# A change to a kernel

A Trainium2 kernel in Tile. Each change is traced through the code before it is run; then its result is given, and at the end why.

## The inputs

From the reference program:

~~~python
D_MODEL = 1024
BATCH = 1
SEQ = 1024
DEPTH = 2
N_MIXERS = 2
N_ATTN_LAYERS = (DEPTH + 1) // 2
N_REC_LAYERS = DEPTH // 2
HEAD_DIM = 64
N_HEADS = D_MODEL // HEAD_DIM
N_KV_HEADS = 2
GROUP = N_HEADS // N_KV_HEADS
ATTN_WIDTH = N_HEADS * HEAD_DIM
KV_WIDTH = N_KV_HEADS * HEAD_DIM
ATTN_IN = 2 * ATTN_WIDTH + 2 * KV_WIDTH
WINDOW = 128
ATTN_BLOCK = 128
ROPE_THETA = 500000.0
ROPE_DIM = HEAD_DIM // 4
REC_HEADS = 8
REC_KEY_DIM = 128
REC_VALUE_DIM = D_MODEL // REC_HEADS
FORGET_DIM = REC_HEADS * REC_KEY_DIM
REC_WIDTH = REC_HEADS * REC_VALUE_DIM
REC_IN = 2 * FORGET_DIM + 2 * REC_WIDTH
REC_CHUNK = 32
NORM_EPS = 1e-6
kernel_name = "hybrid_swa_sink_hgrn2_interleaved"
_drawn_inputs = setup_inputs
def setup_inputs(seed: int = 0) -> dict:
    key = jax.random.key(seed)
    ks = jax.random.split(key, 16)
    f32 = jnp.float32
    x = jax.random.normal(ks[0], (BATCH, SEQ, D_MODEL), f32)
    offsets = jax.random.randint(ks[1], (BATCH, 1), 0, 4096, dtype=jnp.int32)
    positions = offsets + jnp.arange(SEQ, dtype=jnp.int32)[None, :]
    pre_norm_w = 1.0 + 0.02 * jax.random.normal(ks[2], (DEPTH, D_MODEL), f32)
    post_norm_w = 1.0 + 0.02 * jax.random.normal(ks[3], (DEPTH, D_MODEL), f32)
    attn_w_in = jax.random.normal(ks[4], (N_ATTN_LAYERS, D_MODEL, ATTN_IN), f32) * D_MODEL ** -0.5
    attn_b_in = 0.02 * jax.random.normal(ks[5], (N_ATTN_LAYERS, ATTN_IN), f32)
    attn_sinks = 0.5 * jax.random.normal(ks[6], (N_ATTN_LAYERS, N_HEADS), f32)
    attn_w_out = jax.random.normal(ks[7], (N_ATTN_LAYERS, ATTN_WIDTH, D_MODEL), f32) * ATTN_WIDTH ** -0.5
    attn_b_out = 0.02 * jax.random.normal(ks[8], (N_ATTN_LAYERS, D_MODEL), f32)
    rec_w_in = jax.random.normal(ks[9], (N_REC_LAYERS, D_MODEL, REC_IN), f32) * D_MODEL ** -0.5
    rec_lb_logits = 0.5 * jax.random.normal(ks[10], (DEPTH, FORGET_DIM), f32)
    rec_gnorm_w = 1.0 + 0.02 * jax.random.normal(ks[11], (N_REC_LAYERS, REC_VALUE_DIM), f32)
    rec_w_out = jax.random.normal(ks[12], (N_REC_LAYERS, REC_WIDTH, D_MODEL), f32) * REC_WIDTH ** -0.5
    return {"x": x, "positions": positions, "pre_norm_w": pre_norm_w, "post_norm_w": post_norm_w,
            "attn_w_in": attn_w_in, "attn_b_in": attn_b_in, "attn_sinks": attn_sinks,
            "attn_w_out": attn_w_out, "attn_b_out": attn_b_out, "rec_w_in": rec_w_in,
            "rec_lb_logits": rec_lb_logits, "rec_gnorm_w": rec_gnorm_w, "rec_w_out": rec_w_out}
def setup_inputs(seed=0):
    import zlib
    import numpy as np
    out = dict(_drawn_inputs(seed))
    spreads = {}
    factors = {'post_norm_w': 2.861, 'attn_sinks': 5.794, 'rec_gnorm_w': 4.678}
    for name, (base, spread) in spreads.items():
        noise = np.random.default_rng([zlib.crc32(name.encode()), seed]).standard_normal(out[name].shape)
        drawn = base * np.exp(spread * noise) if base else spread * noise
        out[name] = __import__('jax').numpy.asarray(drawn.astype(out[name].dtype))
    for name, factor in factors.items():
        out[name] = (out[name] * factor).astype(out[name].dtype)
    return out
~~~

## The kernel

This version passes the check below. Parts that the changes do not touch are left out, as marked.

~~~python
import numpy as np
import concourse.bass as bass
from concourse import mybir
F32 = mybir.dt.float32
F32R = mybir.dt.float32r
BF16 = mybir.dt.bfloat16
I32 = mybir.dt.int32
U8 = mybir.dt.uint8
AF = mybir.ActivationFunctionType
ALU = mybir.AluOpType
AX = mybir.AxisListType
PSUM = bass.MemoryType.PSUM
DRAM = bass.MemoryType.DRAM
P = 128
T = 1024
D = 1024
# ... lines 17 to 55 left out
def emit(tc, I, out):
# ... lines 57 to 65 left out
    with top:
# ... lines 67 to 69 left out
        dp = top.enter_context(tc.tile_pool(name="dram", bufs=1, space=DRAM))
# ... lines 71 to 74 left out
        tz, td, sd = [[dp.tile([4 * P, 512], F32, name=f"{n}{i}") for i in range(4)] for n in ("tz", "td", "sd")]
# ... lines 76 to 85 left out
        def hp():
            return tc.high_priority(offset=HP)
# ... lines 88 to 91 left out
        QZ, QO = (100, 108, 104, 112), (120, 128, 116, 124)
        SRC, INTO, E = [I["w"][i] for i in range(100)], {}, {}
        def entries(name, src, into=None):
            E[name] = len(SRC)
            for k in range(4):
                if into is not None:
                    INTO[len(SRC)] = (k, *into)
                SRC.append(I["w"][src + k] if isinstance(src, int) else src[k * P:(k + 1) * P, :])
        for e in (("z1", QZ[0]), ("zS3", sd[0], (1, 1)), ("z7", tz[0]), ("zS2", sd[1], (0, 2)), ("z6", tz[1]), ("z4", tz[2]),
                  ("zS1", sd[2], (1, 3)), ("z5", tz[3]), ("zS4", sd[3], (0, 4)), ("z3", QZ[3]), ("z2", QZ[2]),
                  ("o1", QO[0]), ("o7", td[0]), ("o6", td[1]), ("o4", td[2]), ("o5", td[3]), ("o3", QO[3]), ("o2", QO[2])):
# ... lines 103 to 105 left out
        W = {"phase": 0, "pos": 0, "bank": 0, "plan": [], "split": 0, "fetch": 0, "left": {}, "place": {}, "dmas": {}, "split_ins": {}, "free": list(zip(whi, wlo))}
# ... lines 107 to 126 left out
        def advance(end=NS):
            while W["split"] < end:
# ... lines 129 to 142 left out
                with ExitStack() if W["plan"] else hp():
# ... lines 144 to 169 left out
        def mm(shape=(P, 512), tag="mm"):
            if W["plan"]:
# ... lines 172 to 174 left out
        def product(ps, k, stat, mov, first=0, last=NK - 1):
            (sh, sl), (mh, ml) = stat, mov
            for i, (a, b) in enumerate(((sh, mh), (sh, ml), (sl, mh))):
                W["mm"] = pe.matmul(ps, a, b, start=(k == first and i == 0), stop=(k == last and i == 2),
                                    skip_group_check=first is None)
            W["pos"] += 1
            while W["plan"] and W["plan"][0][0] <= W["pos"]:
                W["plan"].pop(0)[1]()
        def later(d, f, block=99):
            W["plan"].append((W["pos"] + d, f, block))
            W["plan"].sort(key=lambda e: e[0])
# ... lines 186 to 193 left out
        def proj_nat(first, t, c0=0, c1=512, tag="mm"):
            ps = mm((P, c1 - c0), tag)
            c = slice((t % 4) * P, (t % 4 + 1) * P)
# ... lines 197 to 209 left out
        def row_rstd(pool, xt, junk=None):
            if junk is None:
# ... lines 212 to 215 left out
        def norm_rows(pool, xt, hn, r=None):
            v.tensor_scalar(hn, xt, row_rstd(pool, xt) if r is None else r, None, op0=ALU.mult)
# ... lines 218 to 233 left out
        def xt_load(dst, k, half):
            sy.dma_start(dst[:, k, :], I["xt"][k * P:(k + 1) * P, half * 512:(half + 1) * 512])
# ... lines 236 to 246 left out
        def rope_tables(sp, cosT, sinT, cosK, tK):
# ... lines 248 to 252 left out
            def neg_frac(x):
                t = t1 if x is t0 else t1[:, 0, :]
# ... lines 255 to 279 left out
            def tables(half):
                cs = slice(half * 512, (half + 1) * 512)
# ... lines 282 to 284 left out
            def key_rows(half):
                cs = slice(half * 512, (half + 1) * 512)
                nc.gpsimd.tensor_scalar(cosK[:, cs], cosT[:, cs], cst[:, C_MK:C_MK + 1], cst[:, C_MK + 1:C_MK + 2],
                                        op0=ALU.mult, op1=ALU.add)
            def for_keys():
                m32 = sp.tile([P, M_L], I32, name="m32")
                nc.sync.dma_start(m32, I["msk"][:, :M_L])
# ... lines 292 to 299 left out
        def layer0():
# ... lines 301 to 314 left out
            def scaled(ps, half, t=None):
                if half:
                    return ps
                if t is None:
# ... lines 319 to 323 left out
            def q_unit(g, ct, half, ps=None, at=None, sc=None):
                if ps is None:
                    ps = proj_feat(q_first(g, ct), half)
                with hp():
                    b = bias(2 + 4 * g + ct)
                    cs = slice(half * 512, (half + 1) * 512)
                    if sc is None:
                        sc = scaled(ps, half)
                    ps = sc
                    if at is None:
# ... lines 334 to 337 left out
                    hs = slice(8 * g, 8 * g + 8)
                    own = lambda x: ql if ql is not None else x.bitcast(F32R)
                    if ct == 0:
                        qf = qp.tile([P, 512], F32, tag="th", bufs=3, name="qf") if half else ps
                        tB = qp.tile([P, 512], F32, tag="th", bufs=3, name="qtB")
                        nc.scalar.activation(qf, ps, AF.Identity, bias=b)
                        for o, i in ((0, 64), (64, 0)):
                            v.tensor_tensor(tB[o:o + 64], qf[i:i + 64], sinT[o:o + 64, cs], op=ALU.mult)
                        v.tensor_tensor(qf, qf, cosT[:, cs], op=ALU.mult)
                        v.tensor_tensor(qf, qf, tB, op=ALU.add)
                        nc.scalar.activation(qh, qf, AF.Copy)
                        ql = own(qf)
                        v.tensor_tensor(ql, qf, qh.bitcast(F32), op=ALU.subtract)
# ... lines 351 to 359 left out
            with pool("start", "right") as sp:
# ... lines 361 to 370 left out
                def x_load(j, half):
                    t = half * 4 + j
                    sy.dma_start(rows[half][j], I["x"][t * P:(t + 1) * P, :])
# ... lines 374 to 391 left out
                with tc.high_priority(offset=1000):
# ... lines 393 to 458 left out
                def k_unit(half):
                    cs = slice(half * 512, (half + 1) * 512)
# ... lines 461 to 466 left out
                    for o in range(4):
                        s1, s2 = slice(32 * o, 32 * o + 8), slice(32 * (o ^ 1), 32 * (o ^ 1) + 8)
                        s3 = slice(64 * (o % 2), 64 * (o % 2) + 8)
# ... lines 470 to 483 left out
                def v_unit(half, ps=None, sc=None):
                    if ps is None:
                        ps = proj_feat(0, half)
                    with hp():
                        ps = scaled(ps, half) if sc is None else sc
# ... lines 489 to 529 left out
            with pool("att", "right") as ap:
# ... lines 531 to 558 left out
                def scores(g, b, par):
# ... lines 560 to 571 left out
                    for hp in range(2):
# ... lines 573 to 577 left out
                        dst = sm[:, hp * 2:hp * 2 + 2, :P]
                        if b > 0:
                            nc.scalar.activation(dst, ps[:, :, 64:64 + P], AF.Copy)
                        src = ps[:, :, :nkk].rearrange("p i (u c) -> p i u c", c=64)[:, :, ::-3 if b else -1, :]
                        mk = msk[:, :P] if b else msk[:, P:]
                        v.copy_predicated(dst.rearrange("p i (u c) -> p i u c", c=64),
# ... lines 584 to 596 left out
                def turned(g, b, par):
# ... lines 598 to 606 left out
                    for l, src in enumerate((pTh, pTl)):
                        if b > 0:
                            r = slice(64 - 64 * l, 128 - 64 * l)
                            nc.gpsimd.affine_select(mY[r, :, :64], src[64:, :, :64].bitcast(F32), [[0, 4], [-1, 64]],
                                                    ALU.is_gt, 0.0, base=0, channel_multiplier=1)
                        r = slice(64 * l, 64 * l + 64)
# ... lines 613 to 649 left out
                def at_once(f, *a):
                    with tc.high_priority(offset=2000):
# ... lines 652 to 659 left out
                def g_split(half, p0=0, p1=8):
                    assert half or not any(e[2] < 8 + 4 for e in W["plan"])
# ... lines 662 to 674 left out
                while W["plan"]:
                    W["plan"].pop(0)[1]()
# ... lines 677 to 681 left out
        def out0_consts(ka):
            bout = [ka.tile([P, 512], F32, tag="qh", bufs=2, name=f"bout{i}") for i in range(2)]
            for i in range(2):
                nc.sync.dma_start(bout[i], I["bc"][0:1, i * 512:(i + 1) * 512].to_broadcast([P, 512]))
# ... lines 686 to 697 left out
        def output0(o, fp, vo1):
            a21 = {}
            def sums(k, half, pt, scale):
                a1, a2 = vo1[:, k % 4, :], vo1[:, 4 + k % 4, :]
                r = slice(k % 4 * P, k % 4 * P + P)
# ... lines 703 to 717 left out
            nc.sync.dma_start(wpost, I["bc"][1:2, :].to_broadcast([P, D]))
# ... lines 719 to 722 left out
            def row(t):
# ... lines 724 to 727 left out
                nc.sync.dma_start(xr, I["x"][t * P:(t + 1) * P, :])
                xn = xns[t] = fp.tile([P, D], F32, tag="xn", bufs=2, name="xn")
                for i, yh in enumerate((o["y"][t], y)):
                    cs = slice(i * 512, (i + 1) * 512)
# ... lines 732 to 749 left out
        def mixer1(fast, vo, rp, p1z):
            def i_unit(c, t):
                ps = proj_nat(52 if c == 0 else 76, t)
                nc.scalar.activation(vo[c][:, t, :], ps, AF.Copy)
            m32 = rp.tile([P, M_N - M_L], I32, tag="S", name="m32")
            nc.sync.dma_start(m32, I["msk"][:, M_L:])
            msk = rp.tile([P, M_N - M_L], U8, name="msk")
# ... lines 757 to 759 left out
            def qf_unit(h, isf, half):
                ps = proj_feat(60 + 4 * h + 2 * isf + 8 * (h // 4), half)
                cs = slice(half * 512, (half + 1) * 512)
                if (h, isf) not in qfk:
                    if isf and fast:
                        qfk[h, 1] = Fs[h % 2]
                    else:
                        qfk[h, isf] = rp.tile([P, T], F32, tag="qf"[isf], bufs=2 if isf else nb3, name="qf")
                dst = qfk[h, isf][:, cs]
                if not isf:
                    sg = rp.tile([P, 512], F32, tag="sg", bufs=2, name="sg")
                    nc.scalar.activation(sg, ps, AF.Sigmoid)
                    v.tensor_tensor(dst, ps, sg, op=ALU.mult)
                else:
                    if (h, 2) not in qfk:
                        qfk[h, 2] = rp.tile([P, T], F32, tag="k", bufs=nb3, name="kk")
                    kk = qfk[h, 2][:, cs]
                    lb, ol = lbt[:, 1, h:h + 1], lbt[:, 0, h:h + 1]
                    nc.scalar.activation(dst, ps, AF.Sigmoid)
                    nc.scalar.activation(kk, ps, AF.Sigmoid, scale=-1.0)
                    nc.gpsimd.tensor_scalar(dst, dst, ol, lb, op0=ALU.mult, op1=ALU.add)
                    nc.gpsimd.tensor_scalar(kk, kk, ol, 1.0, op0=ALU.mult, op1=ALU.mult)
            def scores_tree(X, F, Y):
                sc = rp.tile([P, 8, P], F32, tag="sc", bufs=2, name="sc")
                for b4 in range(2):
                    ps = pp.tile([P, 4, P], F32, tag="s", name="pss")
                    for i in range(4):
                        cs = slice((b4 * 4 + i) * P, (b4 * 4 + i + 1) * P)
# ... lines 788 to 792 left out
                for l in range(7):
# ... lines 794 to 798 left out
                    for c in range(8):
                        bs = slice(c * (64 // n), (c + 1) * (64 // n))
                        nc.tensor.matmul(ps[:, c, :], Y[:, c * P:(c + 1) * P], Xv[:, bs, 1, :], start=True, stop=True)
                    dst = sc.rearrange("p c (b two n) -> p c b two n", two=2, n=n)[:, :, :, 1, :]
                    mk = msk[:, 64 * l:64 * (l + 1)].rearrange("p (b n) -> p b n", n=n)
                    v.copy_predicated(dst, mk.unsqueeze(1).to_broadcast([P, 8, 64 // n, n]),
# ... lines 805 to 809 left out
                    nt = rp.tile([P, nb], F32, tag=f"tot{l}", name="tot")
# ... lines 811 to 813 left out
            if fast:
                scs = [rp.tile([P, 8, P], F32, name=f"sc{i}") for i in range(2)]
                F1 = rp.tile([P, T], F32, name="F1")
                E1 = rp.tile([P, T], F32, name="E1")
                Fs = [rp.tile([P, T + 16], F32, name=f"gate{i}") for i in range(2)]
                def zeros():
# ... lines 820 to 822 left out
            def scores_block(h, Q, F, K):
# ... lines 824 to 826 left out
                U = rp.tile([P, T], F32, tag="U", name="U")
                V = rp.tile([P, T], F32, tag="V", name="V")
# ... lines 829 to 834 left out
                tt = rp.tile([P, 6, 32], F32, tag="tt", bufs=2, name="tt")
# ... lines 836 to 846 left out
                nc.gpsimd.tensor_copy(M2[:, :, 1, :], Q2[:, :, 1, :])
                nc.gpsimd.tensor_copy(N2[:, :, 0, :], K2[:, :, 0, :])
                v.tensor_tensor(N2[:, :, 1, :], K2[:, :, 1, :], r2, op=ALU.mult)
                v.tensor_tensor(Q2[:, :, 1, :], Q2[:, :, 1, :], e1, op=ALU.mult)
                nc.gpsimd.tensor_tensor(K2[:, :, 0, :], K2[:, :, 0, :], e2, op=ALU.mult)
                X, Y = Q, K
                ps = pp.tile([P, 8, 32], F32, tag="s", name="psd")
                for c in range(8):
                    for o in range(0, P, 32):
                        cs = slice(c * P + o, c * P + o + 32)
                        nc.tensor.matmul(ps[o:o + 32, c, :], V[:, cs], U[:, cs], start=True, stop=True)
                for o in range(0, P, 32):
                    r = slice(o, o + 32)
                    mk = msk[r, M_D - M_L + o:M_D - M_L + o + 32]
                    v.copy_predicated(sc[r, :, r], mk.unsqueeze(1).to_broadcast([32, 8, 32]), ps[r])
                ps = pp.tile([P, 4, 32], F32, tag="s", name="pss")
                for c in range(8):
                    for j in range(2):
                        o, q = c * P + 64 * j, 64 * j + 32 * (c % 2)
                        nc.tensor.matmul(ps[q:q + 32, c // 2, :], Y[:, o:o + 32], X[:, o + 32:o + 64], start=True, stop=True)
                for o in (0, 64):
                    for q in range(2):
                        nc.scalar.activation(sc[o:o + 32, q::2, o + 32:o + 64], ps[o + 32 * q:o + 32 * q + 32], AF.Copy)
                for n, tot in ((32, t32), (64, t64)):
                    Xv, Yv = blk(X, n), blk(Y, n)
                    nb = T // (2 * n)
                    tv = tot.rearrange("p (b two) -> p b two", two=2)
                    v.tensor_tensor(Xv[:, :, 1, :], Xv[:, :, 1, :], tv[:, :, 0:1].to_broadcast([P, nb, n]), op=ALU.mult)
                    nc.gpsimd.tensor_tensor(Yv[:, :, 0, :], Yv[:, :, 0, :], tv[:, :, 1:2].to_broadcast([P, nb, n]),
                                            op=ALU.mult)
                    if n == 32:
                        ps = pp.tile([P, 4, 64], F32, tag="s", name="psq")
                        for c in range(8):
                            for o in (0, 32):
                                q = 64 * (c % 2) + o
                                nc.tensor.matmul(ps[q:q + 32, c // 2, :], Y[:, c * P + o:c * P + o + 32],
                                                 X[:, c * P + 64:(c + 1) * P], start=True, stop=True)
                        for q in range(2):
                            nc.scalar.activation(sc[:64, q::2, 64:], ps[64 * q:64 * q + 64], AF.Copy)
                return sc, X, Y, t128
            def rec(h):
                vt = vo[h // 4]
                hc = slice((h % 4) * P, (h % 4 + 1) * P)
                ins = (qfk[h, 0], qfk[h, 1], qfk[h, 2])
                sc, X, Y, tot = scores_block(h, *ins) if fast else scores_tree(*ins)
                yn = rp.tile([P, 8, P], F32, tag="yn", name="yn")
                S = rp.tile([P, 8, P], F32, tag="S", name="S")
                for b4 in range(2):
                    pt = pp.tile([P, 4, P], F32, tag="t", name="pst")
                    for i in range(4):
                        c = b4 * 4 + i
                        nc.tensor.transpose(pt[:, i, :], Y[:, c * P:(c + 1) * P], ident)
                    nc.scalar.activation(yn[:, b4 * 4:b4 * 4 + 4, :], pt, AF.Copy)
                    pk = pp.tile([P, 4, P], F32, tag="o", name="psk")
                    for i in range(4):
                        c = b4 * 4 + i
                        if c < 7:
                            nc.tensor.matmul(pk[:, i, :], yn[:, c, :], vt[:, c, hc], start=True, stop=True)
                    for i in range(4):
                        c = b4 * 4 + i
                        if c == 0:
                            v.tensor_copy(S[:, 1, :], pk[:, 0, :])
                        elif c < 7:
                            v.scalar_tensor_tensor(S[:, c + 1, :], S[:, c, :], tot[:, c:c + 1], pk[:, i, :],
                                                   op0=ALU.mult, op1=ALU.add)
                ss = rp.tile([P, 8], F32, tag="oss", bufs=2, name="oss")
                for b4 in range(2):
                    po = pp.tile([P, 4, P], F32, tag="o", name="pso")
                    for i in range(4):
                        c = b4 * 4 + i
                        nc.tensor.matmul(po[:, i, :], sc[:, c, :], vt[:, c, hc], start=True, stop=(c == 0))
                        if c > 0:
                            nc.tensor.matmul(po[:, i, :], X[:, c * P:(c + 1) * P], S[:, c, :], start=False, stop=True)
                    for i in range(4):
                        jk = rp.tile([P, P], F32, tag="jk", name="jk")
                        nc.scalar.activation(jk, po[:, i, :], AF.Square, scale=P ** -0.5,
                                             accum_out=ss[:, b4 * 4 + i:b4 * 4 + i + 1])
                    r = rstd_of(rp, ss[:, b4 * 4:b4 * 4 + 4], 4)
                    v.tensor_tensor(vt[:, b4 * 4:b4 * 4 + 4, hc], po, r.unsqueeze(2).to_broadcast([P, 4, P]), op=ALU.mult)
            QF = [(0, 0), (1, 0), (0, 1), (1, 1)]
# ... lines 927 to 957 stand in the diff
                return [F1, E1] + [a.rearrange("p a b -> p (a b)") for a in scs]
            return [rp.tile([P, D], F32, tag="sc", bufs=2, name="xr") for i in range(2)]
        def next_phase():
            W["phase"] += 1
            advance()
        def part(ps, left, e, t, more, cols=(0, 512)):
            c = slice(t * P, (t + 1) * P)
            for k in range(4):
                hi, lo = left[k]
                product(ps, k, (hi[:, c], lo[:, c]), weight(E[e], k, *cols), None if more else 0, 3)
                used(E[e] + k)
        def quad(k0, half):
            return [act[k0 + k, half] for k in range(4)]
        def first_part(t, dst):
            ps = mm()
            part(ps, quad(0, 0), "z1", t, False)
            nc.scalar.activation(dst, ps, AF.Copy)
        def final1(vo, fp, p1z, spare):
            def pair(tag, bufs=1):
                x = fp.tile([P, 2, 512], F32, tag=tag, bufs=bufs, name="pair")
                return [x[:, i, :] for i in range(2)]
            (z3, u30), (u31, u32), (u33, p10), (p11, p12) = (pair(t, 3) for t in ("q", "k", "q", "k"))
            p13 = spare.pop()[:, :512]
            wpost = fp.tile([P, D], F32, tag="q", bufs=3, name="wpost1")
            xrb = [fp.tile([P, D], F32, tag="k", bufs=3, name="xr")] + spare
            p1z.append(z3)
            u3, p1 = [u30, u31, u32, u33], [p10, p11, p12, p13]
            sgs = [fp.tile([P, 512], F32, tag="sg", bufs=2, name="sg") for i in range(2)]
            ssall = fp.tile([P, 2, 9], F32, name="ssall")
            af = {(k, 1): x for ks, t in (((0, 1), "U"), ((2, 3), "V"), ((4, 5), "yn"), ((6, 7), "S")) for k, x in zip(ks, pair(t))}
            af.update({(k, 0): vo[k // 4][:, 4 + k % 4, :] for k in range(NK)})
            a11, a21, a12, a22 = ([af[k0 + k, half] for k in range(4)] for k0, half in ((4, 0), (4, 1), (0, 0), (0, 1)))
            def split(pair, x):
                nc.scalar.activation(pair[0], x, AF.Copy)
                v.tensor_tensor(pair[1], x, pair[0].bitcast(F32), op=ALU.subtract)
            def turned(half, ks):
                for k in ks:
                    pt = pp.tile([P, 512], F32, tag="to"[k % 2], name="pst")
                    for j in range(4):
                        nc.tensor.transpose(pt[:, j * P:(j + 1) * P],
                                            vo[k // 4][:, half * 4 + j, (k % 4) * P:(k % 4 + 1) * P], ident)
                    nc.scalar.activation(af[k, half], pt, AF.Copy, scale=cst[:, C_GN:C_GN + 1])
            def row_part(c, t, y, x, ss):
                jk = sgs[t % 2]
                nc.scalar.activation(jk, y, AF.Square, scale=D ** -0.5, accum_out=ss)
                v.tensor_tensor(x, y, wpost[:, c * 512:(c + 1) * 512], op=ALU.mult)
            def add_eps(ss, eps):
                nc.gpsimd.tensor_scalar(ss, ss, eps, 1.0, op0=ALU.add, op1=ALU.mult)
            xrs = {}
            def x_rows(t):
                xrs[t] = xrb[t % len(xrb)]
                nc.sync.dma_start(xrs[t], x1d[t * P:(t + 1) * P, :])
            def finish(t, ss, eps, y0, y1):
                r = rstd_of(fp, ss, 1, eps)
                xr = xrs[t]
                for i, yh in enumerate((y0, y1)):
                    cs = slice(i * 512, (i + 1) * 512)
                    v.scalar_tensor_tensor(xr[:, cs], yh, r, xr[:, cs], op0=ALU.mult, op1=ALU.add)
# ... lines 1016 to 1022 stand in the diff
            for t in range(4):
                ps = mm()
                part(ps, quad(0, 1), "z7", t, False)
                nc.scalar.activation(u3[t], ps, AF.Copy)
            next_phase()
            for t in range(4):
                ps = mm()
                part(ps, quad(0, 0), "z6", t, False)
                v.tensor_tensor(p1[t], ps, p1z[t], op=ALU.add)
                v.tensor_tensor(u3[t], u3[t], p1[t], op=ALU.add)
            next_phase()
            for t in range(4):
                ps = mm(tag="to"[t % 2])
                part(ps, quad(4, 1), "z4", t, False)
                sg = sgs[t % 2]
                v.tensor_tensor(sg, ps, u3[t], op=ALU.add)
                gate(0, 4 + t, sg)
            p53 = []
            for t in range(4):
                p53.append(mm(tag=banks[t]))
                part(p53[t], quad(0, 1), "z5", t, False)
                v.tensor_tensor(u3[t], p53[t], u3[t], op=ALU.add)
                gate(1, 4 + t, u3[t])
                if t > 1:
                    turned(1, (2 * t - 4, 2 * t - 3))
            for t in range(4):
                part(p53[t], quad(0, 0), "z3", t, True)
                v.tensor_tensor(p1[t], p53[t], p1[t], op=ALU.add)
                gate(1, t, p1[t])
                if t > 1:
                    turned(1, (2 * t, 2 * t + 1))
            for t in range(4):
                ps = mm(tag="to"[t % 2])
                part(ps, quad(4, 0), "z2", t, False)
                v.tensor_tensor(p1z[t], ps, p1z[t], op=ALU.add)
                gate(0, t, p1z[t])
                if t in (1, 2):
                    turned(0, (2 * t + 2, 2 * t + 3))
                    for k in (2 * t - 2, 2 * t - 1):
                        split(act[4 + k, 1], a11[k])
                        v.tensor_tensor(a11[k], a11[k], a21[k], op=ALU.subtract)
                        split(act[k, 1], a11[k])
            nc.sync.dma_start(wpost, I["bc"][2:3, :].to_broadcast([P, D]))
            p12 = []
            for t in range(4):
                p12.append(mm(tag=banks[t]))
                part(p12[t], quad(4, 1), "o1", t, False)
                nc.scalar.activation(p1[t], p12[t], AF.Copy)
                v.tensor_tensor(a11[t], a22[t], a11[t], op=ALU.subtract)
                split(act[t, 0], a11[t])
                if t in (1, 2):
                    turned(0, (2 * t - 2, 2 * t - 1))
            for t in range(4):
                ps = mm(tag="to"[t % 2])
                part(ps, quad(0, 1), "o7", t, False)
                nc.scalar.activation(u3[t], ps, AF.Copy)
                split(act[4 + t, 0], a22[t])
                v.tensor_tensor(a21[t], a21[t], a22[t], op=ALU.add)
                split(act[4 + t, 1], a21[t])
            for t in range(4):
                ps = mm(tag="to"[t % 2])
                part(ps, quad(0, 0), "o6", t, False)
                v.tensor_tensor(p1[t], ps, p1[t], op=ALU.add)
                v.tensor_tensor(u3[t], u3[t], p1[t], op=ALU.add)
                v.tensor_tensor(a11[t], a12[t], a11[t], op=ALU.subtract)
                split(act[t, 1], a11[t])
            for t in range(4):
                ps = mm(tag="to"[t % 2])
                part(ps, quad(4, 0), "o4", t, False)
                x_rows(4 + t)
                v.tensor_tensor(a22[t], ps, u3[t], op=ALU.add)
                ss = ssall[:, 0, 4 + t:5 + t]
                row_part(0, 4 + t, a22[t], a22[t], ss)
                add_eps(ss, EPS)
                split(act[t, 0], a12[t])
            p53 = []
            for t in range(4):
                p53.append(mm(tag="to"[t % 2]))
                part(p53[t], quad(4, 1), "o5", t, False)
                v.tensor_tensor(u3[t], p53[t], u3[t], op=ALU.add)
# ... lines 1103 to 1117 left out
        def network(fast):
            keep, oc = layer0()
            with pool("vo", "left") as vp:
                vo = [o0.rearrange("p a (b c) -> p (a b) c", b=2), vp.tile([P, 8, 512], F32, name="vo1")]
                with pool("fin0", "right") as fp:
                    output0(oc, fp, vo[1])
                keep.close()
                with pool("p1z", "right") as zp:
                    p1z = [zp.tile([P, 512], F32, name=f"p1z{t}") for t in range(3)]
                    with pool("rec", "left") as rp:
                        final1(vo, rp, p1z, mixer1(fast, vo, rp, p1z))
        nc.scalar.dma_start(cst[:, C_INV:], I["cst"])
        nc.scalar.dma_start(pos, I["pos"].unsqueeze(0).to_broadcast([8, 16, 64]))
        o0v = o0.rearrange("p a (b c) -> p (a b) c", b=2)
        xt_load(o0v, 0, 0)
        for f in FIRST[:2]:
            nc.sync.dma_start(wraw[f], I["w"][f])
        for k in range(1, 4):
            xt_load(o0v, k, 0)
        for f in FIRST[2:]:
            nc.sync.dma_start(wraw[f], I["w"][f])
# ... lines 1139 to 1153 left out
        def arm(fast):
            W.update(phase=0, split=0, fetch=NR, left={}, place={}, free=list(zip(whi, wlo)))
            network(fast)
# ... lines 1157 to 1160 left out
def host_arrays(x, positions, pre_norm_w, post_norm_w, attn_w_in, attn_b_in, attn_sinks, attn_w_out, attn_b_out,
# ... lines 1162 to 1171 left out
    def qf(h0):
        return slots_feat(np.concatenate([wr[:, s + h * P:s + (h + 1) * P] for h in range(h0, h0 + 4) for s in (0, 1024)],
                                         axis=1))
    w = np.concatenate([slots_feat(wa[:, c0:c1]) for c0, c1 in ((128, 256), (384, 768), (256, 384), (0, 128), (768, 1280),
                                                        (1792, 2304), (1280, 1792))]
                       + [slots(np.asarray(attn_w_out)[0]), slots(wr[:, 2048:2560]), qf(0), slots(wr[:, 2560:3072]),
                          qf(4), slots(wr[:, 3072:]), slots(np.asarray(rec_w_out)[0])], axis=0)
    cst = np.zeros((P, C_N), f)
# ... lines 1180 to 1187 left out
    msk = np.zeros((P, M_N), np.int32)
# ... lines 1189 to 1205 left out
def kernel(**inputs):
# ... lines 1207 to 1211 left out
    I = {k: nc.dram_tensor(f"in_{k}", a.shape, mybir.dt.from_np(a.dtype), kind="ExternalInput").ap()
         for k, a in arrays.items()}
    out = nc.dram_tensor("out_0_dram", (T, D), F32, kind="ExternalOutput").ap()
    with tile.TileContext(nc, schedule_with_timeline_sim=True) as tc:
        emit(tc, I, out)
    r = run_bass_kernel_spmd(nc, [{f"in_{k}": a for k, a in arrays.items()}], core_ids=[0])
    return r.results[0]["out_0_dram"].reshape(1, T, D)
~~~

## The check

Each version is built for the chip and then run in the instruction-level simulator with its race detector on. The run must end, and the outputs must be finite and agree with the reference within bounds. A version can fail by a data race, a semaphore race, a deadlock, NaN or inf, wrong values, a read of memory that it has not written, or a refusal by the build. The simulator fills memory that was never written with NaN and refuses most reads of bytes that still belong to an earlier tile. Tile gives a tile its slot at its first write; tiles of one tag take their slots in the order in which the code first writes them, while other ready work may be reordered; a deadlock over slots is found when the kernel is built.

## Change 1, to the kernel above

~~~diff
--- before.py
+++ after.py
@@ -927,31 +927,36 @@
             qf = lambda h: [lambda u=u: qf_unit(h, *u) for u in QF]
             iu = lambda c: [lambda t=t: i_unit(c, t) for t in range(8)]
             def weight_sums(k, quarters, dst, neg):
-                b = [rp.tile([P, 2, 512], F32, tag=t, name="bq") for t in ("yn", "S")]
-                b11, b21, b12, b22 = (x[:, i, :] for x in b for i in range(2))
-                for q, x in zip(quarters, (b11, b12, b21, b22)):
-                    nc.sync.dma_start(x, I["w"][q + k])
+                b11, b12, b22 = p1z
+                for q, x in zip(quarters, (b11, b12, None, b22)):
+                    if x is not None:
+                        nc.sync.dma_start(x, I["w"][q + k])
                 if neg:
                     v.tensor_tensor(b22, b12, b22, op=ALU.subtract)
                 else:
                     v.tensor_tensor(b22, b22, b12, op=ALU.subtract)
                 v.tensor_tensor(b12, b12, b11, op=ALU.subtract)
                 v.tensor_tensor(b11, b11, b22, op=ALU.subtract if neg else ALU.add)
+                r = slice(k * P, (k + 1) * P)
+                for d, x in ((3, b12), (0, b22), (1, b11)):
+                    nc.sync.dma_start(dst[d][r], x)
+                b21 = b12
+                nc.sync.dma_start(b21, I["w"][quarters[2] + k])
                 v.tensor_tensor(b21, b21, b11, op=ALU.subtract)
-                for d, x in zip(dst, (b22, b11, b21, b12)):
-                    nc.sync.dma_start(d[k * P:(k + 1) * P, :], x)
+                nc.sync.dma_start(dst[2][r], b21)
             rc = lambda h: [lambda: rec(h)]
-            def with_sums(units, *a):
-                ws = [lambda k=k: weight_sums(k, *a) for k in range(4)]
-                return units[:1] + ws[:1] + units[1:3] + ws[1:2] + units[3:5] + ws[2:3] + units[5:7] + ws[3:] + units[7:]
+            wz, wo = ([lambda k=k: weight_sums(k, q, d, n) for k in range(4)] for q, d, n in ((QZ, tz, True), (QO, td, False)))
+            def ahead(h):
+                with tc.high_priority(offset=1200):
+                    rec(h)
             def first_parts():
                 next_phase()
                 for t in range(3):
                     first_part(t, p1z[t])
-            plan = iu(0)
-            wo = [lambda k=k: weight_sums(k, QO, td, False) for k in range(4)]
-            plan = plan[:1] + wo[:1] + plan[1:3] + wo[1:2] + plan[3:5] + wo[2:3] + plan[5:7] + wo[3:] + plan[7:] + qf(0) + ([zeros] if fast else []) + qf(1) + rc(0) + qf(2) + rc(1) + qf(3) + rc(2) + with_sums(iu(1), QZ, tz, True) + rc(3)
-            plan += qf(4) + qf(5) + rc(4) + qf(6) + rc(5) + qf(7) + rc(6) + [first_parts] + rc(7)
+            i1 = iu(1)
+            plan = iu(0) + qf(0) + ([zeros] if fast else []) + qf(1) + wz[:1] + rc(0) + qf(2) + wz[1:2] + rc(1) + qf(3) + wz[2:3]
+            plan += rc(2) + i1[:4] + wz[3:] + i1[4:] + wo[:1] + rc(3) + qf(4) + wo[1:2] + qf(5) + wo[2:3] + rc(4) + qf(6)
+            plan += wo[3:] + rc(5) + qf(7) + [lambda: ahead(6), first_parts, lambda: ahead(7)]
             for u in plan:
                 u()
             if fast:
@@ -1016,7 +1021,7 @@
                     nc.sync.dma_start(out[t * P:(t + 1) * P, cs], xr[:, cs])
             def gate(c, t, z):
                 nc.scalar.activation(z, z, AF.Silu)
-                nc.gpsimd.tensor_tensor(vo[c][:, t, :], vo[c][:, t, :], z, op=ALU.mult)
+                v.tensor_tensor(vo[c][:, t, :], vo[c][:, t, :], z, op=ALU.mult)
             banks = ["mm", "mm", "s", "s"]
             first_part(3, p1z[3])
             next_phase()
~~~

### Trace

1. Inventory of the diff, in order.
 - `weight_sums`: the two [P,2,512] tiles of tags "yn" and "S" go. The three p1z tiles [P,512] are used instead, with the third quarter (q2) loaded later into b12's tile. Stores go to `dst[3]`, `dst[0]`, `dst[1]`, then `dst[2]`.
 - `with_sums` goes. The joint `wz, wo` line and `ahead` (priority offset 1200 around `rec`) arrive.
 - The plan is rebuilt: tz sums are spread from before rec(0) into iu(1), td sums from before rec(3) to before rec(5), and rec(6) and rec(7) are raised.
 - `gate`: the multiply moves from GpSimd to VectorE.

2. Values in `weight_sums`. Before, the quarters (q0,q1,q2,q3) went to b11,b12,b21,b22. The new zip `(b11, b12, None, b22)` keeps q3 in b22 and skips q2. For neg: b22 = q1−q3, b12 = q1−q0, b11 = q0−b22. Without neg: b22 = q3−q1, b12 = q1−q0, b11 = q0+b22. The last line is q2 − b11 with the new b11, as before. Destinations before: d0=b22, d1=b11, d2=b21, d3=b12. The new triples `(3, b12), (0, b22), (1, b11)` and `dst[2][r]` give the same map. Values agree.

3. Does the reload of b12 destroy data that is still needed? `b21 = b12` is followed by a DMA into the tile whose old contents the `dst[3]` store reads. The Trainium skill says that two DMAs on one queue are not ordered by that queue and that a completion-semaphore wait is needed. The store is a traced reader of a pool tile and the load a traced writer of it, so the framework emits the write-after-read wait. Every DVE read of old b12 (the b22 line and its own update) is also a tracked access. The subtraction waits on the load, and the final store on the subtraction. For k=1, loads into b11 and b22 wait on k=0's stores to `dst[1]` and `dst[0]`, and b12 on the `dst[2]` store. At k=3 the same chain holds.

4. Is p1z of the right length and free at each call? `p1z = [... for t in range(3)]` is built before `mixer1` is called. `p1z.append(z3)` stands in `final1`, whose arguments, `mixer1(...)` included, are evaluated first. All eight calls therefore unpack three entries. `first_parts` writes `p1z[0..2]` after `wo[3:]` in the plan, so its ScalarE copies come after the last stores in program order and get waits. No live z1 partial exists during the sums.

5. First write of p1z is now earlier, before rec(0). It lies in the "right" pool region opened after fin0 ends and `keep.close()`. Could that be a circular wait? The earlier tiles' releases depend on layer 0 and `output0` work only, all earlier in the code; none of it needs a tz or td row. The wait runs in one direction and ends.

6. Are tz and td rows complete before a weight fetch is written in the code? Entry numbers: z1=100, zS3=104, z7=108, zS2=112, z6=116, z4=120, zS1=124, z5=128, zS4=132, z3=136, z2=140, o1=144, o7=148. tz is first read at 108, td at 148. `wz[3]` now comes after i1[:4], where slots 76..83 are in use; formerly the last tz sum came after seven units of the same eight slots. That is no later, so tz is no worse off. td moved from iu(0) (slots 52..59) to just after qf(6). Head 6 uses 60+24+8=92 to 95, so a fetch would have to run 52 entries ahead to meet 148. At 2 KiB per partition per entry that is about 104 KiB of raw buffers beside hi/lo pairs. The fetch lines are left out, so the depth is not fixed here, but the distance exceeds anything the printed code suggests. DRAM tiles are tracked, so a read later in the code waits for its store.

7. Order of recurrences and projections. Old: qf0, qf1, rc0, qf2, rc1, qf3, rc2, iu1, rc3, qf4, qf5, rc4, qf6, rc5, qf7, rc6, first_parts, rc7. New, without sums: identical. The rings "q", "f", "k" and the fixed `Fs[h % 2]` see the same sequence; e.g. qf(7) rewrites `Fs[1]` after rec(5) has read it. Slot order `76..83` then 84 for the weights is also unchanged.

8. Can the raised priority cause a slot cycle or race? rec(6) and rec(7) use the single-buffered "U", "V", "yn", "S" and PSUM tags "s", "t", "o". Tiles of one tag are first written in code order, so rec(5) obtains its tiles before rec(6) on every tag. rec(7) needs no first_parts result, and `first_part` uses "mm" by `mm()`'s default tag. rec contains no `product`, so no weight split falls under the offset. Data dependencies still hold whatever the priority; rec(6) follows qf(6) by its tiles. The cycle does not form.

9. Removing the "yn"/"S" uses: [P,2,512] and [P,8,P] are both 4096 bytes per partition, and rec still declares those tags, so the pool sizes stay. p1z is unchanged in size.

10. `gate` on VectorE: `vo[c][:, t, :]` and z (sgs, u3, p1 or p1z) are all SBUF fp32, 128 partitions from 0, so both inputs start in the same quadrant; the Trainium skill ties the two-input hang to different quadrants. In-place same-address output is elementwise. The preceding Silu on ScalarE and the later transposes in `turned` are tracked. Legal.

11. Operand forms: `dst[d][r]` is a row slice of a [512,512] DRAM tile, [128,512], equal to the tile; `I["w"][q + k]` matches, being loaded into wraw in the same form.

12. Weighing: no certain fault was found. The riskiest access is the q2 load over b12 while its store may be in flight, closed by the tracked tile dependency; next is the later td production, closed by 52 entries of distance, with the fetch depth left out. A build deadlock from priorities remains a small possibility. The forecast is that the version passes.

Verdict before the run: it passes the check (chance of passing: 86 in 100).

### Result

The version produced NaN or inf.

~~~text
NonfiniteError: tz0_72 has 65536 nan elements, 100%
~~~

## Trying a fix

The message counts 65536 nan elements, 100%, in `tz0_72`. That is 128 by 512, one `z7` weight block of `tz[0]`. The inner lambdas on the `wz, wo = (...)` line bind only `k=k`; `q`, `d` and `n` stay variables of the outer generator. Unpacking runs that generator through its second triple before the plan calls any lambda, so all eight calls use `QO, td, False`. The four `wz` calls write `td`, and `tz` is never written. The store map of step 2 and the placement of step 6 hold only for calls given the right arguments. The change set this off by replacing `with_sums`, whose `*a` was fixed per call. A repair can freeze each triple when its lambda is made; defaults do so without moving any sum. Other printed lambdas in the plan bind their loop names or use function arguments.

~~~diff
--- before.py
+++ after.py
@@ -946,5 +946,6 @@
                 nc.sync.dma_start(dst[2][r], b21)
             rc = lambda h: [lambda: rec(h)]
-            wz, wo = ([lambda k=k: weight_sums(k, q, d, n) for k in range(4)] for q, d, n in ((QZ, tz, True), (QO, td, False)))
+            wz, wo = ([lambda k=k, q=q, d=d, n=n: weight_sums(k, q, d, n) for k in range(4)]
+                      for q, d, n in ((QZ, tz, True), (QO, td, False)))
             def ahead(h):
                 with tc.high_priority(offset=1200):
~~~

The four `wz` calls now read `QZ` and fill all rows of the four `tz` tiles, the last after `i1[:4]`; the `wo` calls still fill `td`. Tile and store counts stay the same, so no space is added. The DMA over `b12` is a tracked access. Remaining risks are a fetch of `td` written before `wo[3:]`, whose depth is left out, and an ordering trouble from `ahead`, which the NaN may have hidden. Passing is likely. Chance of passing: 87 in 100.

The patched version passed the check.

The pass confirms the cause and the cure: the eight calls keep their own triples, and each `tz` and `td` row gets its store. It adds no ordering of its own and gives up nothing of the change. It does not show what the patched version does on a chip, where it was not run. One detail in the cause is loose: `lambda: ahead(6)` and `lambda: ahead(7)` take literals, neither a bound loop name nor a function argument. They are safe, and no other place needs mending.

## Why change 1 failed

The rule comes from the code's language, Python: a lambda looks up an enclosing variable when it is called, not when it is made. Before the change, `with_sums` received its arguments through a call of its own, and the `wo` list named `QO, td, False` outright.

A chip would be harmed: the products that read `tz` would use whatever DRAM held, so the second layer's result would be wrong (not run).

The trace in hindsight. Step 6 failed. It asked whether the "tz and td rows" were complete in time and placed `wz[3]` after `i1[:4]`, assuming that a `wz` lambda writes `tz`. No step quoted the line that builds `wz, wo`. Step 1 noted that they "arrive" and went on to say that tz sums are spread from before rec(0) into iu(1) and td sums from before rec(3) to before rec(5). That is false: no tz sum runs, and the `wz` calls already fill `td` from before rec(0). Evaluating `wz[0]()` by hand would have shown it, since the parameter list is `k=k` alone.

Step 2 checked the arithmetic for both values of `neg` without asking which value each call receives; in the failing version it is False in all eight. Step 6's "no worse off" for `tz` is therefore false. Step 12 named the reload into `b12` as the riskiest access. That reload stands unchanged in the patched version, which passed.

To carry over. When a change builds deferred calls in a comprehension or generator, check for every free name in the lambda what value it holds at call time. Then confirm that each destination buffer gets a store from some actual call.
